# A change to a kernel

A Trainium2 kernel in raw Bass. Each change is traced through the code before it is run; then its result is given, and at the end why.

## The inputs

From the reference program:

~~~python
D_MODEL = 1024
BATCH = 1
SEQ = 512
DEPTH = 2
N_MIXERS = 2
EPS = 1e-6
NEG_INF = -1e30
HG_HEADS = 8
HG_DK = 128
HG_DV = D_MODEL // HG_HEADS
HG_CHUNK = 64
NSA_HEADS = 16
NSA_KV = 4
NSA_GROUP = NSA_HEADS // NSA_KV
NSA_HD = D_MODEL // NSA_HEADS
CMP_LEN = 32
CMP_STRIDE = 16
SEL_LEN = 64
SEL_TOPK = 16
WINDOW = 512
Q_BLOCK = 32
FORCED_SCORE = 1e4
D_FF = 2816
CONV_W = 3
DEPTH_2 = 1
D_MIX = D_MODEL
ATT_WIDTH = D_MIX // 2
POOL_WIDTH = D_MIX - ATT_WIDTH
HEAD_DIM = 64
N_HEADS = ATT_WIDTH // HEAD_DIM
IDX_HEADS = 4
IDX_DIM = 64
IDX_ROPE_DIM = 32
INDEX_TOPK = 256
POOL_WINDOWS = (2, 4, 8, 16)
N_POOL_GROUPS = len(POOL_WINDOWS)
POOL_CH = POOL_WIDTH // N_POOL_GROUPS
ROPE_THETA = 10000.0
NORM_EPS = 1e-6
Q_BLOCK_2 = 128
IN_SPLITS = (ATT_WIDTH, ATT_WIDTH, ATT_WIDTH, IDX_HEADS * IDX_DIM, IDX_DIM, IDX_HEADS, POOL_WIDTH)
IN_COLS = sum(IN_SPLITS)
_drawn_inputs = setup_inputs
def setup_inputs(seed=0):
    out = dict(first_inputs(seed))
    for name, value in second_inputs(seed + 1).items():
        if name != "x":
            out[name + "_2"] = value
    return out
def setup_inputs(seed=0):
    import zlib
    import numpy as np
    out = dict(_drawn_inputs(seed))
    spreads = {}
    factors = {'norm_mix': 4.153,
     'norm_ffn': 4.608,
     'hg_gnorm': 6.855,
     'nsa_cmp_pe': 4.018,
     'ffn_conv_b': 6.146,
     'ffn1_norm_2': 4.722,
     'mix_norm_2': 4.058,
     'q_norm_2': 8.0,
     'k_norm_2': 8.0,
     'ffn2_norm_2': 7.487,
     'pool_scale_2': 2.713}
    for name, (base, spread) in spreads.items():
        noise = np.random.default_rng([zlib.crc32(name.encode()), seed]).standard_normal(out[name].shape)
        drawn = base * np.exp(spread * noise) if base else spread * noise
        out[name] = __import__('jax').numpy.asarray(drawn.astype(out[name].dtype))
    for name, factor in factors.items():
        out[name] = (out[name] * factor).astype(out[name].dtype)
    return out
~~~

## The kernel

This version passes the check below. Parts that the changes do not touch are left out, as marked.

~~~python
import numpy as np
import concourse.bass as bass
import concourse.mybir as mybir
F32 = mybir.dt.float32
F32R = mybir.dt.float32r
I32 = mybir.dt.int32
ALU = mybir.AluOpType
ACT = mybir.ActivationFunctionType
AX = mybir.AxisListType
P = 128
S = 512
D = 1024
KD = D // P
TT = S // P
FF = 2816
KF = FF // P
# ... lines 17 to 20 left out
FIRST = 5
UP_GROUPS = KF // 2
# ... lines 23 to 26 left out
    cols, at = [], {}
    def put(name, a):
        a = np.asarray(a, np.float32).reshape(P, -1)
        at[name] = (sum(c.shape[1] for c in cols), a.shape[1])
# ... lines 31 to 54 left out
class Signal:
    def __init__(self, nc, name, table, found):
        self.sem, self.name, self.n = nc.alloc_semaphore(name), name, 0
        self.table, self.found = table, found
    def up(self, key, by=1):
        self.n += by
        assert (self.name, key) not in self.found, (self.name, key)
        self.found[self.name, key] = self.n
        return self.sem, by
# ... lines 64 to 67 left out
    def at(self, key):
        if not self.table:
            return self.sem, 1
        return self.sem, self.table[self.name, key]
class Lane:
    def __init__(self, e):
        self.e, self.passed = e, {}
    def wait_ge(self, sem, value):
        if self.passed.get(sem.name, 0) < value:
            self.e.wait_ge(sem, value)
            self.passed[sem.name] = value
# ... lines 79 to 84 left out
w_high small_act x_in h_high squared rstd act_evac hg_placed_act hg_turned_kept
head_rstd dsa_exp dsa_kept_act query_high heads_high index_kept relu
w_low mod_unit_added mod_ready small_vec vec_copied x_new scaled h_low dve_evac hg_placed hg_query hg_state head_scaled
nsa_max nsa_rec nsa_kept_vec pe_kept gates_kept c_hidden_bias c_hidden_out c_key_low c_value_kept c_zero_vec c_add c_max c_fac
# ... lines 89 to 95 stand in the diff
silu hid_high
mod_rows mod_rows_kept squares_by_vector final_step hid_scaled pool_mean
first_copied up_part pool_sum feature_made
""".split()
class Kernel:
    def __init__(self, nc, io, const_at, table):
        self.nc, self.io, self.const_at = nc, io, const_at
        self.found = {}
        sem = lambda name: Signal(nc, name, table, self.found)
# ... lines 105 to 111 stand in the diff
        self.phase_landed = sem("phase_landed")
        self.pe, self.act, self.dve, self.pool, self.sp = (Lane(e) for e in (nc.tensor, nc.scalar, nc.vector, nc.gpsimd, nc.sync))
# ... lines 114 to 131 left out
        self.h_hi, self.h_lo = sb("h_hi", [P, KD, S], F32R), sb("h_lo", [P, KD, S], F32R)
# ... lines 133 to 136 left out
        self.m_raw = [sb(f"m_raw{i}", [P, 1024]) for i in range(2)]
        self.m_acc = sb("m_acc", [P, 5, 1024])
        self.mod, self.cvec = sb("mod", [P, 2, 6, KD]), sb("cvec", [P, KD])
# ... lines 140 to 144 left out
        self.mod_rows = sb("mod_rows", [P, 1024], at=self.h_at)
        self.first = [self.m_raw[0][:, :], self.m_raw[1][:, :]] + [self.m_acc[:, k, :] for k in (2, 3, 4)]
# ... lines 147 to 152 left out
        at = ar + 81920 + 5 * 512
# ... lines 154 to 170 left out
        at = [self.m_at]
# ... lines 172 to 215 left out
        self.features_raw = sb("features_raw", [P, KD, S], at=ar + 28672)
# ... lines 217 to 223 left out
        self.gate_raw = sb("gate_raw", [P, 2, S], at=m + 16384)
        self.gate_buf = sb("gate_buf", [P, 2, S], at=m + 8192)
        self.w_hi.append(sb("w_hi2", [P, 1024], F32R, at=m))
        self.w_lo.append(sb("w_lo2", [P, 1024], F32R, at=m + 4096))
        self.scratch = {}
        for tag, base, sq in (("first", ar + 18432, None), ("hg", ar, None), ("ffn_a", ar, ar + 2 * KF * 2048), ("nsa", ar, None)):
# ... lines 230 to 232 left out
        self.sq_sum = {tag: sb(f"sq_sum_{tag}", [P, S], at=ar + ((2 * KF + 2) * 2048 if tag.startswith("ffn") else 7 * 2048))
                       for tag in POOL_SQUARES}
# ... lines 235 to 239 left out
        self.rstd_of = {s: sb(f"rstd_{s}", [P, S], at=ar + 73792 if s == "ffn_c" else m + 14336) for s in ("ffn_b", "ffn_c", "dsa")}
# ... lines 241 to 250 left out
    def vectors(self):
        io, at, used = self.io, {}, [0] * 4
# ... lines 253 to 264 left out
        for layer in range(2):
# ... lines 266 to 269 left out
        io, self.unit = self.io, {}
        self.units, self.loads, self.load_at, self.slot, self.slot_before, self.raw_before = [], [], {}, [], [], []
# ... lines 272 to 274 left out
        def load(key, pieces, slot=None):
# ... lines 276 to 281 left out
        def unit(width, fast=None, slots=SPL):
# ... lines 283 to 350 left out
    def raw(self, u):
# ... lines 352 to 356 left out
    def moving(self, feature, kt):
        if feature.startswith("t"):
            return self.feat[feature][:, kt, 0, :], self.feat[feature][:, kt, 1, :]
        kt, tok = kt + 4 * (feature[1] == "2"), slice(256 * (feature[2] == "2"), 256 * (feature[2] == "2") + 256)
        return self.h_hi[:, kt, tok], self.h_lo[:, kt, tok]
    def cb_of(self, tag, j):
# ... lines 363 to 376 stand in the diff
PRODUCTS = {"p5": ("s1", "t1", "Y"), "p1": ("a11", "b11", "X"), "p7": ("s3", "t3", "Z"), "p6": ("s2", "t2", "W"),
            "p2": ("a12", "b21", "X"), "p4": ("a22", "t4", "Z"), "p3": ("s4", "b22", "Y")}
# ... lines 379 to 396 left out
    first = 4 * ((g + (tag in ("ffn_c", "ffn_d"))) % 2)
    return range(first, first + 4)
OUT_PAIRS = {"hg": (0, 1, 2, 3), "nsa": (0, 1, 2, 3), "dsa": (2, 3, 0, 1)}
DSA_GROUPS = (("index", 1536, 324), ("k", 512, 512), ("q", 0, 512), ("u", 1860, 512), ("v", 1024, 512))
INDEX, KEYS, QUERIES, POOLED, VALUES = range(5)
# ... lines 402 to 405 left out
def norm_order(tag):
    return list(range(KD)) if tag == "first" else [4 * half + n for half in halves_of(tag) for n in range(4)]
# ... lines 408 to 420 left out
def sync_program(K):
    nc, sp = K.nc, K.sp
    def weights(n):
        key, slot, pieces = K.loads[n]
        raw_free(K, sp, key, K.raw_before[n])
        for kk, cols, src in pieces:
            two = K.w_raw[slot][:, :].rearrange("p (kk c) -> p kk c", kk=4 if type(key) is tuple else 2)
# ... lines 428 to 449 left out
def tensor_program(K):
    tensor_start(K)
    tensor_hgrn_in(K)
    tensor_hgrn_mix(K)
# ... lines 454 to 468 stand in the diff
    tensor_stay_busy(K, 7, 7)
    tensor_ffn(K, "ffn_b")
    tensor_ffn(K, "ffn_c")
    tensor_dsa_in(K)
    tensor_dsa_mix(K)
    tensor_ffn(K, "ffn_d")
def tensor_stay_busy(K, count, bank):
    for _ in range(count):
        K.nc.tensor.matmul(K.ps[:, bank, 0:256], K.ones, K.const[:, :], start=True, stop=True)
def tensor_start(K):
# ... lines 479 to 486 left out
    for kt in range(KD):
# ... lines 488 to 496 left out
    tensor_norm_rest(K, "first", 0)
    pe.wait_ge(*K["vec_copied"].at(3))
    for part in range(2):
        pe.wait_ge(*K["mod_ready"].at(("first", 8 * part + 7)))
        tensor_mod_columns(K, (0, part), part, 4 + part)
        tensor_stay_busy(K, 12 if part == 0 else 5, 7)
def tensor_mod_columns(K, part, slot, bank):
    for n in range(KD):
# ... lines 505 to 511 stand in the diff
                                     K.m_acc[:, slot, half * 512:half * 512 + 512], start=True, stop=True)
    ins.then_inc(*K["mod_rows"].up(layer))
def tensor_mod_turn(K, layer, bank):
    K.pe.wait_ge(*K["mod_rows_kept"].at(layer))
    for n in range(KD):
        ins = K.nc.tensor.transpose(K.ps[:, bank + n // 4, n % 4 * P:(n % 4 + 1) * P], K.mod_rows[:, n * P:(n + 1) * P], K.ident)
    ins.then_inc(*K["mod_summed"].up(("turned", layer)))
def tensor_square_sum(K, tag, kt):
    sq, order = K.scratch[tag][0], norm_order(tag)
    src, start = sq[kt % 2], kt == order[0]
    if tag in POOL_SQUARES and kt == order[3]:
        K.pe.wait_ge(*K["squares_added"].at((tag, 3)))
        src, start = K.sq_sum[tag], True
    else:
        K.pe.wait_ge(*K["squared"].at((tag, kt)))
# ... lines 527 to 529 left out
    for kt in norm_order(tag)[first:]:
# ... lines 531 to 536 left out
        ins = K.nc.tensor.matmul(K.ps[:, bank, :], K.ones, total[:, :], start=True, stop=True)
# ... lines 538 to 541 left out
def tensor_unit_products(K, tag, u, items, done=None, midway=None):
    n = 0
    for at, (out, lhsT, rhs, start, stop) in enumerate(items):
        if midway and 2 * at == len(items):
            midway()
        ins = K.nc.tensor.matmul(out, lhsT, rhs, start=start, stop=stop)
# ... lines 548 to 557 left out
def feature_items(K, u, banks, moving=None, count=KD, by_bank=False, first=0):
# ... lines 559 to 561 left out
    order = [(kk, n) for kk in range(2) for n in range(4)]
    for kk, n in sorted(order, key=lambda o: o[1]) if by_bank else order:
        kt, c, out = 2 * u[1] + kk, kk * 512 + n * P, K.ps[:, banks[n], :]
# ... lines 565 to 567 left out
def token_items(K, u, banks, width, by_bank=False, features=None, count=KD):
# ... lines 569 to 571 left out
    order = [(kk, t) for kk in range(2) for t in range(TT)]
    for kk, t in sorted(order, key=lambda o: o[1]) if by_bank else order:
        kt, w = 2 * u[1] + kk, slice(kk * 512, kk * 512 + width)
# ... lines 575 to 578 left out
def hid_items(K, u, n, banks, by_token, by_bank=False):
    items, pair = [], n % UP_GROUPS
    hi, lo, hid_hi, hid_lo = K.hi(u), K.lo(u), K.ring_hi[n % 2], K.ring_lo[n % 2]
    order = [(kk, t) for kk in range(2) for t in range(4)]
# ... lines 583 to 593 left out
def tensor_first_unit(K, h_tag, u0, banks, width=None):
    hi, lo = K.hi(u0), K.lo(u0)
    K.pe.wait_ge(*K["w_low"].at(u0))
    for kt in range(2):
# ... lines 598 to 613 left out
def tensor_group(K, h_tag, u0, banks, width=None, beside=None, tag=None, midway=None, first=False):
# ... lines 615 to 623 left out
        at = (u0 + u, pairs[u])
# ... lines 625 to 736 left out
        for after, fn in ((2, turn), (3, carry), (5, square_sum), (4, output)):
# ... lines 738 to 741 left out
def hgrn_pair(K, p):
    flat = lambda t: t.rearrange("p a t -> p (a t)")
    two = slice(2 * p, 2 * p + 2)
# ... lines 745 to 748 left out
    tile, at = K.decay_at[m] if m else (K.proj[:, 8:16, :].rearrange("p h t -> p (h t)"), 0)
# ... lines 750 to 756 left out
def tensor_out_proj(K, tag):
    pe = K.pe
    pe.wait_ge(*K["mod_ready"].at("mod05"))
# ... lines 760 to 763 left out
def tensor_out_unit(K, tag, i, u):
    gi, pair = HALVES[i], OUT_PAIRS[tag][u]
    at = K.unit[tag + "_out", gi] + u
    K.pe.wait_ge(*K["h_low"].at((tag + "_out", 2 * pair + 1)))
    K.pe.wait_ge(*w_low(K, at))
    def done(n):
        if i and n and tag not in PLAIN:
# ... lines 771 to 776 stand in the diff
    def beside(u):
        if u == 2:
            tensor_plain_sum(K, before)
    def emptied(g):
        if tag in FAST and g >= PLAIN_GROUPS:
# ... lines 782 to 785 left out
        else:
            pe.wait_ge(*K["hid_gated"].at((tag, g, 1)))
            pe.wait_ge(*K["hid_conv"].at((tag, g, 1, 2)))
    for g in range(PLAIN_GROUPS if tag in FAST else UP_GROUPS):
# ... lines 790 to 793 left out
        tensor_group(K, tag, K.unit[tag, g], up_banks(tag, g), beside=beside if before and g == 0 else None,
                     first=g == 0 and not before)
    if tag in FAST:
        tensor_fast_up(K, tag, emptied)
# ... lines 798 to 805 stand in the diff
            pe.wait_ge(*K["w_low"].at(u))
            def done(n, h=h):
                if h and n and tag == "ffn_a":
                    tensor_square_sum(K, tag, norm_order(tag)[n + 2])
            if tag == "ffn_d" and h:
# ... lines 811 to 815 left out
            elif tag == "ffn_d" and h:
                items = token_items(K, (u, pair), banks, 512, by_bank=final, features=(K.hid_hi, K.hid_lo), count=KF)
            else:
                items = feature_items(K, (u, pair), banks, (K.hid_hi, K.hid_lo), KF, by_bank=final)
            tensor_unit_products(K, (tag, half), u, items, done if final else None)
# ... lines 821 to 831 stand in the diff
def tensor_ffn_banks(K, tag, g):
    pe = K.pe
    if tag in PLAIN_BEFORE:
        before = PLAIN_BEFORE[tag]
        pe.wait_ge(*K["x_new"].at((before, norm_order(before)[4 * g + 3])))
        if g:
            pe.wait_ge(*K["rstd"].at((before, "ln")))
            if before == "ffn_b":
                pe.wait_ge(*K["final_step"].at("squares"))
        return
    before = {"ffn_a": "hg", "ffn_b": "nsa"}[tag]
# ... lines 843 to 849 stand in the diff
    if role == "X" and tag not in PLAIN_BEFORE:
        return K["act_evac"].at((tag, "gate", g))
# ... lines 852 to 869 left out
        for kt in range(4):
# ... lines 871 to 880 left out
        kt, c, out = 2 * u[1] + kk, slice(kk * 512, kk * 512 + 48), K.ps[0:48, 4, :]
# ... lines 882 to 1093 left out
            tensor_plain_sum(K, "ffn_c")
# ... lines 1095 to 1207 left out
        ins = K.nc.tensor.transpose(K.ps[:, n, j * P:(j + 1) * P], K.xT[:, half * 4 + j, t * P:(t + 1) * P], K.ident)
# ... lines 1209 to 1233 left out
    if fast is not None and fast[2] in ADDED:
        act.wait_ge(*K["pool_sum"].at((*fast[:2], PRODUCTS[fast[2]][0])))
    elif fast is not None and fast[2] in WEIGHTS_IN:
# ... lines 1237 to 1246 left out
    for tile, first, n, src in K.vec_at.values():
# ... lines 1248 to 1252 left out
    for kt in range(KD):
# ... lines 1254 to 1263 left out
def scalar_squares(K, tag, first, last):
    sq, order = K.scratch[tag][0], norm_order(tag)
    for n in range(first, last):
        kt = order[n]
# ... lines 1268 to 1282 left out
def scalar_norm_apply(K, tag, h_tag, bias, need=None):
# ... lines 1284 to 1286 left out
    for kt in range(KD):
        act.wait_ge(*K["scaled"].at((tag, kt)))
        hi, t = K.h_hi[:, kt, :], nt[kt % 4][:, :]
        K.nc.scalar.activation(hi, t, ACT.Identity, bias=bias(kt)).then_inc(*K["h_high"].up((h_tag, kt)))
# ... lines 1291 to 1294 left out
def scalar_norm(K, tag, h_tag, bias, need=None):
# ... lines 1296 to 1301 left out
    kt = norm_order(tag)[n]
# ... lines 1303 to 1306 left out
def scalar_plain_square(K, tag, n):
    kt = norm_order(tag)[n]
    K.act.wait_ge(*K["x_new"].at((tag, kt)))
    for s in PLAIN_SUMS[tag]:
# ... lines 1311 to 1314 left out
        K.nc.scalar.activation(K.plain_sq[s][n % 2][:, :], K.xT[:, kt, :], ACT.Square,
                               scale=K.v["final_norm"][:, kt:kt + 1] if s == "final" else 1.0).then_inc(*K["squared"].up((s, n)))
# ... lines 1317 to 1321 left out
    ins = nc.scalar.activation(r, K.ps[:, bank, :], ACT.Ln, bias=K.eps, scale=1.0 / D)
    if tag == "ffn_c":
        ins = nc.scalar.activation(K.token_rstd, K.ps[:, bank + 1, 0:TT], ACT.Ln, bias=K.eps, scale=1.0 / D)
    ins.then_inc(*K["rstd"].up((tag, "ln")))
    act.wait_ge(*K["rstd"].at((tag, "ln")))
    ins = nc.scalar.activation(r, r, ACT.Exp, scale=-0.5)
    if tag == "ffn_c":
        ins = nc.scalar.activation(K.token_rstd, K.token_rstd, ACT.Exp, scale=-0.5)
# ... lines 1330 to 1333 left out
        nc.scalar.activation(r, r, ACT.Ln, bias=K.eps, scale=1.0 / D).then_inc(*K["rstd"].up(("final", "ln")))
        act.wait_ge(*K["rstd"].at(("final", "ln")))
        nc.scalar.activation(r, r, ACT.Exp, scale=-0.5).then_inc(*K["rstd"].up("final"))
# ... lines 1337 to 1377 left out
        nc.scalar.activation(hgrn_tiles(K, h)[2], K.ps[:, 2 + h % 2, :], ACT.Square).then_inc(*K["squared"].up(("head", h)))
# ... lines 1379 to 1384 left out
        nc.scalar.activation(r, r, ACT.Exp, scale=-0.5).then_inc(*K["head_rstd"].up(h))
# ... lines 1386 to 1395 left out
        for after, fn in ((2, keep_turned), (5, rstd), (4, square), (6, high)):
# ... lines 1397 to 1430 left out
    K.nc.scalar.add_instruction(mybir.InstLoadActFuncSet(name=K.nc.get_next_instruction_name(), act_func_set_id=LN_EXP, ins=[], outs=[]))
def scalar_mod_rows(K, layer, bank):
# ... lines 1433 to 1442 stand in the diff
        for kt in range(4 * (u - 2), 4 * (u - 2) + 4):
            K.act.wait_ge(*K["x_new"].at((before, kt)))
            K.nc.scalar.activation(K.features_raw[:, kt, :], K.xT[:, kt, :], ACT.Copy, scale=K.plain_gain[before][:, kt:kt + 1]) \
                .then_inc(*K["h_high"].up((tag, "raw", kt)))
    if u >= 4:
        name = ("t1", "t3", "t2", "t4")[u - 4]
        K.act.wait_ge(*K["feature_made"].at((tag, name)))
        K.nc.scalar.activation(K.feat[name][:, :, 0, :], K.feat_raw[name][:, :, 1, :], ACT.Copy).then_inc(*K["h_high"].up((tag, name)))
def scalar_fast_up(K, tag, conv):
    nc, act, order, first = K.nc, K.act, fast_order(), K.unit[tag, PLAIN_GROUPS, "p5"]
    early = slice(0, 256)
    def first_sum(g):
        return K.ps[:, fast_bank(tag, g, "X"), :].rearrange("p (f t) -> p f t", f=2)
    def gate(g):
        act.wait_ge(*(K["up_part"].at((tag, g, "gate2")) if conv is None else K["hid_conv"].at((tag, g, 1, 2))))
        nc.scalar.activation(K.gate_buf[:, :, :], K.gate_buf[:, :, :], ACT.Silu).then_inc(*K["silu"].up((tag, g)))
    def begin_conv(g):
        wt, bias = K.v[f"conv_w{conv}"].rearrange("p (w k) -> p w k", w=3), K.v[f"conv_b{conv}"]
        act.wait_ge(*K["act_evac"].at((tag, "gate", g)))
        act.wait_ge(*K["up_part"].at((tag, g, "gate1")))
        act.wait_ge(*K["hid_gated"].at((tag, g - 1) if g > PLAIN_GROUPS else (tag, g - 1, 1)))
        for j in range(2):
            f = 2 * g + j
            nc.scalar.activation(K.gate_buf[:, j, :], K.gate_raw[:, j, :], ACT.Identity, bias=bias[:, f:f + 1], scale=wt[:, 2, f:f + 1])                 .then_inc(*K["act_evac"].up((tag, "conv", g, j)))
    for n, (g, product) in enumerate(order):
        if 0 < n < len(order) + SPL - 3:
            scalar_split(K, first + n + 3)
        if product == "p1":
            act.wait_ge(*K["unit_multiplied"].at(first + n))
            if g > PLAIN_GROUPS:
                act.wait_ge(*K["up_part"].at((tag, g - 1, "gate1")))
            nc.scalar.activation(K.u2[:, :, :], first_sum(g), ACT.Copy).then_inc(*K["first_copied"].up((tag, g)))
            if conv is not None and g > PLAIN_GROUPS:
                gate(g - 1)
        elif product == "p2" and conv is not None:
            act.wait_ge(*K["unit_multiplied"].at(first + n))
            if g > PLAIN_GROUPS:
                act.wait_ge(*K["hid_conv"].at((tag, g - 1, 1, 2)))
            nc.scalar.activation(K.gate_raw[:, :, early], first_sum(g), ACT.Copy).then_inc(*K["act_evac"].up((tag, "gate", g)))
        elif product == "p3":
            if conv is None:
                gate(g)
            else:
                begin_conv(g)
        if g == UP_GROUPS - 1 and product in ("p7", "p6"):
            scalar_hid_high(K, tag, int(product == "p6"))
    if conv is not None:
        gate(UP_GROUPS - 1)
def scalar_hid_high(K, tag, n):
    pair, act = n % UP_GROUPS, K.act
    if n < 2:
        act.wait_ge(*K["unit_multiplied"].at(K.unit[tag, UP_GROUPS - 1, ("p5", "p7")[n]]))
    else:
        act.wait_ge(*K["unit_multiplied"].at(K.unit[tag, "down"] + n - 2))
    act.wait_ge(*K["hid_gated"].at((tag, pair, 1) if pair < PLAIN_GROUPS else (tag, pair)))
    K.nc.scalar.activation(K.ring_hi[n % 2][:, :, :], K.hid[:, 2 * pair:2 * pair + 2, :], ACT.Copy).then_inc(*K["hid_high"].up((tag, n)))
def scalar_ffn(K, tag, conv=False):
    nc, act = K.nc, K.act
    for g in range(PLAIN_GROUPS if tag in FAST else UP_GROUPS):
        u0 = K.unit[tag, g]
        for u in range(4):
# ... lines 1504 to 1511 stand in the diff
                scalar_features(K, tag, 4 * g + u)
        act.wait_ge(*K["unit_multiplied"].at(u0 + 3))
        if tag in FAST and g == PLAIN_GROUPS - 1:
            scalar_split(K, u0 + 7)
        for j in range(2):
            act.wait_ge(*(K["hid_conv"].at((tag, g, j, 2)) if conv else K["hid_scaled"].at((tag, g, j))))
            nc.scalar.activation(K.cb_of(tag, j), K.cb_of(tag, j), ACT.Silu).then_inc(*K["silu"].up((tag, g, j)))
        for j in range(0 if tag in FAST else 2):
# ... lines 1520 to 1533 stand in the diff
            if tag in PLAIN:
                scalar_plain_high(K, tag, n - UP_GROUPS)
                scalar_plain_square(K, tag, n - UP_GROUPS)
            else:
                scalar_squares(K, tag, n - UP_GROUPS, n - UP_GROUPS + 1)
# ... lines 1539 to 1554 left out
def scalar_nsa_in(K):
# ... lines 1556 to 1584 left out
    nc.scalar.activation(K.c_sig[:, :, 0:31], K.ps[:, 7, 0:124].rearrange("p (a b) -> p a b", a=4), ACT.Sigmoid,
                         bias=K.c_bias[:, 0:1]).then_inc(*K["c_gate"].up(0))
# ... lines 1587 to 1589 left out
        at, w = ROW_AT[t], (t + 1) * P
        sc, j = K.n_p[u % 3][:, at:at + w], u % 3
        act.wait_ge(*K["nsa_max"].at((u, t)))
        nc.scalar.activation(sc, sc, ACT.Exp, bias=K.n_mx[:, j, t:t + 1], scale=-1.0, accum_out=K.n_rs[:, j, t:t + 1]) \
            .then_inc(*K["nsa_exp"].up((u, t)))
    def keep_turned(u, bank):
        at, w = {4: (0, 512), 6: (1024, 256)}[bank]
# ... lines 1597 to 1648 left out
def scalar_dsa_in(K):
# ... lines 1650 to 1673 left out
        nc.scalar.activation(ss, ss, ACT.Ln, bias=K.eps, scale=1.0 / 64).then_inc(*K["head_rstd"].up(("dsa", name, "ln")))
        act.wait_ge(*K["head_rstd"].at(("dsa", name, "ln")))
        nc.scalar.activation(ss, ss, ACT.Exp, scale=-0.5).then_inc(*K["head_rstd"].up(("dsa", name)))
# ... lines 1677 to 1680 left out
    def evac(gi, n):
# ... lines 1682 to 1690 left out
        nc.scalar.activation(dst[:, n, :], K.ps[:, 4 * (gi % 2) + n, 0:width], ACT.Copy,
                             scale=1.0 if gi == POOLED else K.token_rstd[:, n:n + 1]).then_inc(*K["act_evac"].up(("dsa", gi, n)))
# ... lines 1693 to 1725 left out
        at, w = ROW_AT[t], (t + 1) * P
        sc, j = K.d_p[u % 3][:, at:at + w], u % 3
        act.wait_ge(*K["dsa_max"].at((u, t)))
        nc.scalar.activation(sc, sc, ACT.Exp, bias=K.d_mx[:, j, t:t + 1], scale=-1.0, accum_out=K.d_rs[:, j, t:t + 1]) \
            .then_inc(*K["dsa_exp"].up((u, t)))
    def keep_turned(u, bank):
        at, w = {4: (0, 512), 6: (1024, 256)}[bank]
# ... lines 1733 to 1765 left out
def vector_program(K):
    vector_start(K)
    vector_hgrn_in(K)
# ... lines 1769 to 1778 stand in the diff
    vector_out_proj(K, "nsa", lambda kt: K.mod[:, 1, 2, kt:kt + 1])
    vector_norm_apply(K, "nsa", "ffn_b", lambda kt: K.mod[:, 1, 4, kt:kt + 1], lambda kt: K.mod[:, 1, 3, kt:kt + 1], "ms14")
    K.nc.vector.tensor_tensor(K.plain_gain["ffn_b"], K.v["final_norm"], K.v["ffn1_norm_2"], ALU.mult).then_inc(*K["small_vec"].up("gain"))
    vector_ffn(K, "ffn_b", lambda kt: K.mod[:, 1, 5, kt:kt + 1], conv=1)
    vector_ffn(K, "ffn_c", lambda kt: 0.5)
# ... lines 1784 to 1787 left out
def vector_split(K, u):
# ... lines 1789 to 1793 left out
    hi = K.half(K.hi(u), width).bitcast(F32)
    K.nc.vector.tensor_tensor(K.half(K.lo(u), width), K.half(K.raw(u), width), hi, ALU.subtract) \
# ... lines 1796 to 1803 stand in the diff
        dve.wait_ge(*K["mod_unit_added"].at((layer, part, kt - 1)))
        ins = K.nc.vector.scalar_tensor_tensor(acc, raw, c, acc, ALU.mult, ALU.add)
    ins.then_inc(*K["mod_unit_added"].up((layer, part, kt)))
def vector_mod_add(K, layer, part, bank):
    K.dve.wait_ge(*K["mod_summed"].at((layer, part)))
    K.nc.vector.tensor_tensor(K.mod[:, layer, part, :], K.ps[:, bank, 0:KD], K.mod_b[:, layer, part, :], ALU.add) \
        .then_inc(*K["mod_ready"].up(f"mod{layer}{part}"))
def vector_mod_add_turned(K, layer, first, bank):
    K.dve.wait_ge(*K["mod_summed"].at(("turned", layer)))
    turned = K.ps[:, bank:bank + 2, :].rearrange("p b (n c) -> p (b n) c", c=P)
    for j in range(4):
        K.nc.vector.tensor_tensor(K.mod[:, layer, first + j, :], turned[:, :, 32 * j], K.mod_b[:, layer, first + j, :], ALU.add) \
            .then_inc(*K["mod_ready"].up(f"mod{layer}{first + j}"))
def vector_scales(K, layer, part, gain):
    dst = K.mod[:, layer, part, :]
    K.dve.wait_ge(*K["mod_ready"].at(f"mod{layer}{part}"))
    K.nc.vector.scalar_tensor_tensor(dst, dst, 1.0, K.v[gain][:, layer * KD:(layer + 1) * KD], ALU.add, ALU.mult) \
        .then_inc(*K["mod_ready"].up(f"ms{layer}{part}"))
def vector_start(K):
# ... lines 1823 to 1838 left out
    for u in range(2 * KD):
        part, kt, slot = u // KD, u % KD, u % FIRST
        acc, c = K.m_acc[:, part, :], K.cvec[:, kt:kt + 1]
# ... lines 1842 to 1893 left out
def vector_plain_tail(K, tag, gain, unit):
    order = norm_order(tag)
# ... lines 1896 to 1951 left out
def vector_hgrn_mix(K):
# ... lines 1953 to 1991 left out
    def states(h):
# ... lines 1993 to 1997 left out
        for c in range(TT - 1):
            add = K.ps[:, 6, c * P:(c + 1) * P]
# ... lines 2000 to 2069 left out
def vector_features(K, tag, u):
    nc, dve, raw = K.nc, K.dve, K.features_raw
# ... lines 2072 to 2096 left out
def vector_fast_up(K, tag, conv):
    nc, dve, first, before = K.nc, K.dve, K.unit[tag, PLAIN_GROUPS, "p5"], PLAIN_BEFORE.get(tag)
    gate_buf, gate_raw, u2 = K.gate_buf, K.gate_raw, K.u2[:, :, :]
    early, late = slice(0, 256), slice(256, 512)
    part = lambda g, name: K["up_part"].at((tag, g, name))
    made = lambda g, name: K["up_part"].up((tag, g, name))
    two = lambda g: K.hid[:, 2 * g:2 * g + 2, :]
# ... lines 2104 to 2106 left out
    def end_conv(g):
        wt = K.v[f"conv_w{conv}"].rearrange("p (w k) -> p w k", w=3)
# ... lines 2109 to 2118 left out
    order = fast_order()
# ... lines 2120 to 2159 left out
def vector_hid_low(K, tag, n):
    pair, ring = n % UP_GROUPS, n % 2
# ... lines 2162 to 2164 left out
def vector_ffn(K, tag, gain, conv=None):
    nc, dve, cb = K.nc, K.dve, [K.cb_of(tag, j) for j in range(2)]
    before = PLAIN_BEFORE.get(tag)
    if conv is not None:
        wt, bias = K.v[f"conv_w{conv}"].rearrange("p (w k) -> p w k", w=3), K.v[f"conv_b{conv}"]
    for g in range(PLAIN_GROUPS if tag in FAST else UP_GROUPS):
# ... lines 2171 to 2210 left out
        for j in range(2):
# ... lines 2212 to 2214 left out
            nc.vector.tensor_tensor(K.hid[:, 2 * g + j, :] if tag in FAST else cb[j], cb[j], ups[j], ALU.mult).then_inc(*K["hid_gated"].up((tag, g, j)))
        for j in range(0 if tag in FAST else 2):
            hi = K.hid_hi[:, 2 * g + j, :]
            dve.wait_ge(*K["hid_high"].at((tag, g, j)))
            nc.vector.tensor_tensor(K.hid_lo[:, 2 * g + j, :], cb[j], hi.bitcast(F32), ALU.subtract) \
                .then_inc(*K["hid_low"].up((tag, g, j)))
    if tag in FAST:
        vector_fast_up(K, tag, conv)
    down, order = K.unit[tag, "down"], norm_order(tag)
    if tag == "ffn_c":
        dve.wait_ge(*K["x_new"].at(("final", KD - 1)))
    for n in range(KF - 1):
# ... lines 2227 to 2235 stand in the diff
        if tag in PLAIN and 0 <= n - UP_GROUPS < 4:
            vector_plain_low(K, tag, n - UP_GROUPS)
        if tag == "ffn_d" and 2 <= n - UP_GROUPS < 6:
            vector_store(K, n - UP_GROUPS - 2, order[0] // 4)
# ... lines 2240 to 2247 left out
def vector_nsa_in(K):
    nc, dve = K.nc, K.dve
    def clear():
        dve.wait_ge(*K["mod_summed"].at((1, 4)))
# ... lines 2252 to 2389 left out
def vector_dsa_in(K):
    nc, dve = K.nc, K.dve
    rounds = iter([(t, n) for t in (3, 2, 1) for n in range(P // 8)])
    def part(t):
# ... lines 2394 to 2519 left out
def vector_add_by_token(K, t, half, gain):
    x = K.out_tok[:, t, half * 512:(half + 1) * 512]
    K.dve.wait_ge(*(K["unit_multiplied"].at(K.unit["ffn_d", "down"] + KF - 1) if t == TT - 1 else K["feature_sum"].at((("ffn_d", half), t))))
    K.nc.vector.scalar_tensor_tensor(x, K.ps[:, 4 + t, :], gain, x, ALU.mult, ALU.add).then_inc(*K["out_copied"].up((t, half)))
# ... lines 2524 to 2527 left out
def gpsimd_program(K):
    K.pool.wait_ge(*K["mod_ready"].at("mod01"))
    for m in range(5):
        o, w = K.const_at[f"level{m}"]
        K.nc.gpsimd.dma_start(K.c2[f"level{m}"], K.io["const2"][:, o:o + w]).then_inc(*K.levels_landed.more("hg"))
    for m in range(34):
        gpsimd_mod_load(K, m)
        if 13 <= m < 20:
            gpsimd_decay(K, m - 12)
    gpsimd_hgrn_mix(K)
# ... lines 2538 to 2556 stand in the diff
    gpsimd_plain_squares(K, "ffn_c")
    gpsimd_phase(K, "dsa", "ffn_c")
    gpsimd_dsa(K)
    gpsimd_plain_squares(K, "dsa")
    gpsimd_sums(K, "ffn_d")
def gpsimd_features_raw(K, tag):
    K.pool.wait_ge(*K["h_low"].at((tag, KD - 1)))
    for j in range(4):
        two = slice(2 * j, 2 * j + 2)
        K.pool.wait_ge(*K["w_low"].at(K.unit[tag, 0] + min(j + 3, 5)))
        K.nc.gpsimd.tensor_tensor(K.features_raw[:, two, :], K.h_hi[:, two, :].bitcast(F32), K.h_lo[:, two, :].bitcast(F32), ALU.add)             .then_inc(*K["pool_sum"].up((tag, "raw", j)))
def gpsimd_sums(K, tag):
    def add(g, name, block, after, value):
        slot = fast_slot(g, after)
        K.pool.wait_ge(*value)
        out = K.w_raw[slot][:, :].rearrange("p (kk c) -> p kk c", kk=4)
        K.nc.gpsimd.dma_start(out, K.blocks[tag, g, block], accum_op=ALU.add).then_inc(*K.sum_landed[sum_signal(g, after)].up((tag, g, name), 16))
    def landed(g, name):
        return K.raw_landed[fast_slot(g, name)].at((tag, g, name))
    def first(g):
        add(g, "s1", "a22", "chain", landed(g, "chain"))
    def third(g):
        add(g, "s3", "a21", "third", landed(g, "third"))
    def summed(g, product, after):
        chain, block = K.w_raw[fast_slot(g, "chain")][:, :], ADDED[product]
        K.pool.wait_ge(*K.raw_landed[fast_slot(g, block)].at((tag, g, block)))
        K.pool.wait_ge(*K["w_low"].at(K.unit[tag, g, after]))
        K.nc.gpsimd.tensor_tensor(chain, chain, K.w_raw[fast_slot(g, block)][:, :], ALU.add).then_inc(*K["pool_sum"].up((tag, g, PRODUCTS[product][0])))
    first(PLAIN_GROUPS)
    third(PLAIN_GROUPS)
    for g in range(PLAIN_GROUPS, UP_GROUPS):
        summed(g, "p6", "p5")
        if g + 1 < UP_GROUPS:
            first(g + 1)
# ... lines 2591 to 2604 stand in the diff
            sq, total = K.plain_sq[s], K.plain_sum[s][:, :]
            K.pool.wait_ge(*K["squared"].at((s, n)))
            if n > 1:
                K.pool.wait_ge(*K["squares_added"].at((s, n - 1)))
            K.nc.gpsimd.tensor_tensor(total, sq[0][:, :] if n == 1 else total, sq[n % 2][:, :], ALU.add) \
                .then_inc(*K["squares_added"].up((s, n)))
# ... lines 2611 to 2634 stand in the diff
    K.nc.gpsimd.tensor_tensor(decay(K, m, 0, KD).unsqueeze(2), ends(d, 0), ends(d, 1), ALU.mult).then_inc(*K["hg_total"].up(m))
def gpsimd_hgrn_mix(K):
    nc, pool = K.nc, K.pool
# ... lines 2638 to 2665 left out
    for i in range(KD + 6):
# ... lines 2667 to 2669 left out
            key(5, 4 + i)
        if 0 <= i - 6:
            gate(i - 6)
def gpsimd_phase(K, tag, after):
    nc = K.nc
    K.pool.wait_ge(*(K["hid_gated"].at((after, UP_GROUPS - 1)) if after in FAST else K["hid_low"].at((after, UP_GROUPS - 1, 1)) if after in PLAIN else
                     K["x_squares_summed"].at((after, norm_order(after)[-1]))))
    for n in {"nsa": ["dist", "dist_c", "slope", "seen"], "dsa": ["cos", "sin", "cos_i", "sin_i", "tri", "corr"]}[tag]:
        o, w = K.const_at[n]
        nc.gpsimd.dma_start(K.c2[n], K.io["const2"][:, o:o + w]).then_inc(*K.phase_landed.more(tag))
    if tag == "nsa":
        for kv in range(2):
            nc.gpsimd.dma_start(K.w1[:, kv, :, :], K.io["nsa_cmp_w1"][0, kv].rearrange("(m p) h -> p m h", p=P)) \
                .then_inc(*K.phase_landed.more(tag))
            nc.gpsimd.dma_start(K.w2[64 * kv:64 * kv + 64, :], K.io["nsa_cmp_w2"][0, kv]).then_inc(*K.phase_landed.more(tag))
        nc.gpsimd.dma_start(K.pe_rows, K.io["nsa_cmp_pe"][0].rearrange("a l d -> (a l) d")).then_inc(*K.phase_landed.more(tag))
    else:
        nc.gpsimd.dma_start(K.pool_w[:, :, :], K.io["pool_w_2"][0].rearrange("g c d -> c g d")).then_inc(*K.phase_landed.more(tag))
        for n, name in enumerate(("q_norm_2", "k_norm_2")):
            nc.gpsimd.dma_start(K.qk_gain[:, n, :], K.io[name][0].partition_broadcast(P)).then_inc(*K.phase_landed.more(tag))
def gpsimd_nsa(K):
# ... lines 2691 to 2693 left out
    def bias(head):
# ... lines 2695 to 2712 left out
    def scale(u):
# ... lines 2714 to 2753 left out
def gpsimd_dsa(K):
# ... lines 2755 to 2778 left out
    def scale(u):
# ... lines 2780 to 2823 left out
_OUT = (1, S, D)
def kernel(**inputs):
# ... lines 2826 to 2831 left out
    def build(counts):
        nc = bacc.Bacc("TRN2", target_bir_lowering=False, num_devices=1)
        io = {}
        for n, a in arrays.items():
            io[n] = nc.dram_tensor("in_" + n, a.shape, mybir.dt.from_np(a.dtype), kind="ExternalInput").ap()
        io["out"] = nc.dram_tensor("out", _OUT, F32, kind="ExternalOutput").ap()
# ... lines 2838 to 2842 left out
~~~

## The check

Each version is built for the chip and then run in the instruction-level simulator with its race detector on. The run must end, and the outputs must be finite and agree with the reference within bounds. A version can fail by a data race, a semaphore race, a deadlock, NaN or inf, wrong values, a read of memory that it has not written, or a refusal by the build. The simulator fills memory that was never written with NaN and refuses most reads of bytes that still belong to an earlier tile.

## Change 1, to the kernel above

~~~diff
--- before.py
+++ after.py
@@ -89,7 +89,7 @@
 dsa_max dsa_rec dsa_kept_vec head_summed
 heads_low index_acc topk_max topk_out masked rotated_v tables_v pool_corrected pooled out_copied x_by_token x_by_token_kept
 hid_conv hid_gated hid_low
-mod_unit_by_pool mod_unit_times_c squares_added
+squares_added
 nsa_bias nsa_scaled key_twice c_zero c_bias c_less c_scaled
 w_low_pool dsa_scaled
 hg_key hg_total gated_g rotated_q rotated_k pool_step
@@ -105,7 +105,7 @@
         self.sig = {n: sem(n) for n in SIGNALS}
         self.raw_landed = [sem(f"raw_landed{i}") for i in range(RAW + MORE_RAW)]
         self.sum_landed = [sem(f"sum_landed{i}") for i in range(4)]
-        self.mod_landed = [sem(f"mod_landed{i}") for i in range(2)]
+        self.mod_landed = [sem(f"mod_landed{i}") for i in range(3)]
         self.first_landed = [sem(f"first_landed{i}") for i in range(FIRST)]
         self.first_rows_landed, self.rows_landed, self.x_landed = sem("first_rows_landed"), sem("rows_landed"), sem("x_landed")
         self.levels_landed, self.out_stored = sem("levels_landed"), sem("out_stored")
@@ -363,14 +363,25 @@
         return self.gate_buf[:, j, :] if tag in FAST else self.cb[j][:, :]
     def half(self, t, width):
         return t[:, :].rearrange("p (a b) -> p a b", a=2)[:, :, 0:width]
-MOD_BY_VECTOR = 40
-MOD_BESIDE = [(0, 2, 0), (0, 3, 1), (0, 4, 2), (0, 5, 3), (1, 5, 0), (1, 0, 0), (1, 1, 1), (1, 2, 2), (1, 3, 3), (1, 4, 4)]
+MODS_HG, MODS_A = 40, 72
+def mod_signal(m):
+    return m % 3 if MODS_HG <= m < MODS_A else m % 2
+def mod_buffer(K, m):
+    if m >= MODS_A:
+        return K.m_acc[:, 2 + m % 2, :]
+    return (K.m_raw[0][:, :], K.m_raw[1][:, :], K.m_acc[:, 4, :])[mod_signal(m)]
+def mods_beside(tag, n):
+    if tag == "ffn_a":
+        first = MODS_HG + n + (n + 1) // 2
+        return range(first, min(first + 1 + (n + 1) % 2, MODS_A))
+    return range(MODS_A + n, MODS_A + n + 1) if tag == "ffn_b" and n < KD else ()
+MOD_BESIDE = [(0, 2, 0), (0, 3, 1), (0, 4, 2), (0, 5, 3), (1, 0, 0), (1, 1, 0), (1, 2, 1), (1, 3, 2), (1, 4, 3), (1, 5, 4)]
 POOL_SQUARES = ("hg", "ffn_a", "nsa")
 HALVES = (1, 0)
 PLAIN = {"ffn_b": "ffn_c", "ffn_c": "dsa_in", "dsa": "ffn_d"}
 PLAIN_BEFORE = {h_tag: tag for tag, h_tag in PLAIN.items()}
 PLAIN_SUMS = {"ffn_b": ("ffn_b", "final"), "ffn_c": ("ffn_c",), "dsa": ("dsa",)}
-FAST = ("ffn_b", "ffn_c", "ffn_d")
+FAST = ("ffn_a", "ffn_b", "ffn_c", "ffn_d")
 PLAIN_GROUPS = 2
 MORE_RAW = 6
 FAST_SPL = 3
@@ -454,15 +465,16 @@
     tensor_out_proj(K, "hg")
     tensor_norm_rest(K, "hg", 6)
     K.pe.wait_ge(*K["x_new"].at(("hg", 7)))
-    K.pe.wait_ge(*K["mod_unit_added"].at((1, 5, KD - 1)))
-    tensor_mod_columns(K, (1, 5), 0, 5)
+    K.pe.wait_ge(*K["mod_unit_added"].at((1, 0, KD - 1)))
+    tensor_mod_columns(K, (1, 0), 0, 5)
     tensor_stay_busy(K, 4, 7)
     tensor_ffn(K, "ffn_a")
     tensor_norm_rest(K, "ffn_a", 6)
-    K.pe.wait_ge(*K["mod_unit_by_pool"].at((1, 4, KD - 1)))
     K.pe.wait_ge(*K["x_new"].at(("ffn_a", 7)))
-    tensor_mod_columns(K, (1, 4), 4, 6)
-    tensor_stay_busy(K, 4, 3)
+    for part in (2, 3, 4):
+        K.pe.wait_ge(*K["mod_unit_added"].at((1, part, KD - 1)))
+        tensor_mod_columns(K, (1, part), part - 1, part + 3)
+    tensor_stay_busy(K, 1, 3)
     tensor_nsa_in(K)
     tensor_nsa_mix(K)
     tensor_norm_rest(K, "nsa", 6)
@@ -505,7 +517,7 @@
         ins = K.nc.tensor.matmul(K.ps[:, bank, n:n + 1], K.m_acc[:, slot, n * P:(n + 1) * P], K.ones[:, 0:1], start=True, stop=True)
     ins.then_inc(*K["mod_summed"].up(part))
 def tensor_mod_rows(K, layer, bank):
-    K.pe.wait_ge(*(K["mod_unit_by_pool"].at((1, 3, KD - 1)) if layer else K["mod_unit_added"].at((0, 5, KD - 1))))
+    K.pe.wait_ge(*K["mod_unit_added"].at((0, 5, KD - 1)))
     for half in range(2):
         for slot in range(4):
             ins = K.nc.tensor.matmul(K.ps[32 * slot:32 * slot + 32, bank + half, :], K.ones[:, 0:32],
@@ -771,6 +783,7 @@
             tensor_square_sum(K, tag, norm_order(tag)[n + 2])
     items = feature_items(K, (at, pair), range(4 * gi, 4 * gi + 4), by_bank=u == 3, first=2 * OUT_PAIRS[tag][0])
     tensor_unit_products(K, (tag, gi), at, items, done if u == 3 else None)
+MOD_AMID = {"ffn_a": (1, 0), "ffn_b": (5, 4)}
 def tensor_ffn(K, tag):
     pe = K.pe
     before = PLAIN_BEFORE.get(tag)
@@ -798,8 +811,8 @@
     for h, half in enumerate(halves_of(tag)):
         banks = range(4 * half, 4 * half + 4)
         emptied(UP_GROUPS - 2 + h)
-        if tag == "ffn_a" and h:
-            pe.wait_ge(*K["mod_ready"].at("mod13"))
+        if tag in MOD_AMID and h:
+            pe.wait_ge(*K["mod_ready"].at("mod1%d" % MOD_AMID[tag][0]))
         for pair in range(UP_GROUPS):
             u, final = K.unit[tag, "down"] + h * UP_GROUPS + pair, pair == UP_GROUPS - 1
             pe.wait_ge(*K["hid_low"].at((tag, h * UP_GROUPS + pair) if tag in FAST else (tag, pair, 1)))
@@ -821,11 +834,11 @@
             if tag == "ffn_d" and h == 0 and pair == 4:
                 emptied(UP_GROUPS - 1)
                 tensor_x_by_token(K, halves_of(tag)[1])
-            if tag == "ffn_a" and h == 0 and pair == 4:
+            if tag in MOD_AMID and h == 0 and pair == 8:
+                part, slot = MOD_AMID[tag]
                 emptied(UP_GROUPS - 1)
-                tensor_mod_rows(K, 1, 0)
-            elif tag == "ffn_a" and h == 0 and pair == 7:
-                tensor_mod_turn(K, 1, 2)
+                pe.wait_ge(*K["mod_unit_added"].at((1, part, KD - 1)))
+                tensor_mod_columns(K, (1, part), slot, 0)
             if h and 1 <= pair < 5:
                 if tag == "ffn_d":
                     tensor_store(K, pair - 1, halves_of(tag)[0])
@@ -843,7 +856,7 @@
     if g == 0:
         pe.wait_ge(*K["rstd"].at((before, "ln")))
     elif tag == "ffn_a":
-        pe.wait_ge(*K["mod_ready"].at("mod15"))
+        pe.wait_ge(*K["mod_ready"].at("mod10"))
     pe.wait_ge(*K["x_new"].at((before, 3)))
 FREED_BY = {"X": "gate0", "Y": "gate1", "Z": "up0", "W": "u2"}
 def fast_freed(K, tag, g, role):
@@ -1433,10 +1446,6 @@
     K.act.wait_ge(*K["mod_rows"].at(layer))
     K.nc.scalar.activation(K.mod_rows[:, :], K.ps[:, bank:bank + 2, :].rearrange("p b c -> p (b c)"), ACT.Copy) \
         .then_inc(*K["mod_rows_kept"].up(layer))
-def scalar_mod_unit(K, m):
-    raw, kt = K.m_raw[m % 2][:, :], m % KD
-    K.act.wait_ge(*K.mod_landed[m % 2].at(m))
-    K.nc.scalar.activation(raw, raw, ACT.Copy, scale=K.cvec[:, kt:kt + 1]).then_inc(*K["mod_unit_times_c"].up(m))
 def scalar_features(K, tag, u):
     before = PLAIN_BEFORE.get(tag)
     if before and 2 <= u < 4:
@@ -1504,8 +1513,6 @@
             scalar_split(K, u0 + u + 2)
             if tag in FAST and (g, u) == (PLAIN_GROUPS - 1, 3):
                 scalar_split(K, u0 + 6)
-            if tag == "ffn_a" and g < 10:
-                scalar_mod_unit(K, MOD_BY_VECTOR + 4 * g + u)
             if g == 0 and u == 2 and tag in PLAIN_BEFORE:
                 scalar_plain_rstd(K, PLAIN_BEFORE[tag])
             if tag in FAST:
@@ -1520,14 +1527,12 @@
             act.wait_ge(*K["hid_gated"].at((tag, g, j)))
             nc.scalar.activation(K.hid_hi[:, 2 * g + j, :], K.cb[j][:, :], ACT.Copy).then_inc(*K["hid_high"].up((tag, g, j)))
     if tag in FAST:
-        scalar_fast_up(K, tag, 1 if conv else None)
+        scalar_fast_up(K, tag, {"ffn_a": 0, "ffn_b": 1}.get(tag))
     down = K.unit[tag, "down"]
     for n in range(KF - 1):
         scalar_split(K, down + n + 2)
         if tag in FAST and n + 2 < KF:
             scalar_hid_high(K, tag, n + 2)
-        if tag == "ffn_a" and n == 5:
-            scalar_mod_rows(K, 1, 0)
         if tag == "ffn_d" and 5 <= n < 9:
             scalar_x_by_token(K, n - 5, halves_of(tag)[1])
         if tag != "ffn_d" and 0 <= n - UP_GROUPS < 4:
@@ -1769,10 +1774,11 @@
     vector_hgrn_mix(K)
     vector_out_proj(K, "hg", lambda kt: K.mod[:, 0, 2, kt:kt + 1], 4)
     vector_norm_apply(K, "hg", "ffn_a", lambda kt: K.mod[:, 0, 4, kt:kt + 1], lambda kt: K.mod[:, 0, 3, kt:kt + 1], "ms04")
-    vector_mod_add(K, 1, 5, 5)
+    vector_mod_add(K, 1, 0, 5)
     vector_ffn(K, "ffn_a", lambda kt: K.mod[:, 0, 5, kt:kt + 1], conv=0)
     vector_norm_apply(K, "ffn_a", "nsa_in", lambda kt: K.mod[:, 1, 1, kt:kt + 1], lambda kt: K.mod[:, 1, 0, kt:kt + 1], "ms11")
-    vector_mod_add(K, 1, 4, 6)
+    for part in (2, 3, 4):
+        vector_mod_add(K, 1, part, part + 3)
     vector_scales(K, 1, 4, "norm_ffn")
     vector_nsa_in(K)
     vector_nsa_mix(K)
@@ -1796,8 +1802,8 @@
         .then_inc(*K["w_low"].up(u))
 def vector_mod_unit(K, m):
     dve, (layer, part, slot), kt = K.dve, MOD_BESIDE[m // KD], m % KD
-    raw, acc, c = K.m_raw[m % 2][:, :], K.m_acc[:, slot, :], K.cvec[:, kt:kt + 1]
-    dve.wait_ge(*K.mod_landed[m % 2].at(m))
+    raw, acc, c = mod_buffer(K, m), K.m_acc[:, slot, :], K.cvec[:, kt:kt + 1]
+    dve.wait_ge(*K.mod_landed[mod_signal(m)].at(m))
     if kt == 0:
         ins = K.nc.vector.tensor_scalar(acc, raw, c, None, ALU.mult)
     else:
@@ -2227,9 +2233,12 @@
         vector_split(K, down + n + 2)
         if tag in FAST and n + 2 < KF:
             vector_hid_low(K, tag, n + 2)
-        if tag == "ffn_a" and n == 8:
-            vector_mod_add_turned(K, 1, 0, 2)
-            vector_scales(K, 1, 1, "norm_mix")
+        for m in mods_beside(tag, n):
+            vector_mod_unit(K, m)
+        if tag in MOD_AMID and n == 9:
+            vector_mod_add(K, 1, MOD_AMID[tag][0], 0)
+            if tag == "ffn_a":
+                vector_scales(K, 1, 1, "norm_mix")
         if n == UP_GROUPS:
             for kt in order[:4]:
                 vector_add_to_x(K, tag, kt, gain)
@@ -2538,19 +2547,24 @@
     for m in range(34, 39):
         gpsimd_mod_load(K, m)
     gpsimd_squares(K, "hg")
-    for m in range(39, 42):
+    gpsimd_mod_load(K, 39)
+    gpsimd_features_raw(K, "ffn_a")
+    gpsimd_sums(K, "ffn_a")
+    for m in range(MODS_HG, MODS_HG + 20):
         gpsimd_mod_load(K, m)
-    for m in range(MOD_BY_VECTOR, 80):
-        gpsimd_mod_unit(K, m)
-        if m + 2 < 80:
-            gpsimd_mod_load(K, m + 2)
-    gpsimd_squares(K, "ffn_a")
+    for n in range(1, 4):
+        gpsimd_square(K, "ffn_a", n)
+        for m in range(MODS_HG + 18 + 2 * n, MODS_HG + 20 + 2 * n):
+            gpsimd_mod_load(K, m)
+    for m in range(MODS_HG + 26, MODS_A):
+        gpsimd_mod_load(K, m)
     gpsimd_phase(K, "nsa", "ffn_a")
     gpsimd_nsa(K)
     gpsimd_squares(K, "nsa")
-    if "ffn_b" in FAST:
-        gpsimd_features_raw(K, "ffn_b")
-        gpsimd_sums(K, "ffn_b")
+    gpsimd_features_raw(K, "ffn_b")
+    gpsimd_sums(K, "ffn_b")
+    for m in range(MODS_A, 80):
+        gpsimd_mod_load(K, m)
     gpsimd_plain_squares(K, "ffn_b")
     if "ffn_c" in FAST:
         gpsimd_sums(K, "ffn_c")
@@ -2591,14 +2605,16 @@
         summed(g, "p3", "p6")
         if g + 1 < UP_GROUPS:
             third(g + 1)
+def gpsimd_square(K, tag, n):
+    sq, acc, order = K.scratch[tag][0], K.sq_sum[tag], norm_order(tag)
+    K.pool.wait_ge(*K["squared"].at((tag, order[n])))
+    if n > 1:
+        K.pool.wait_ge(*K["squares_added"].at((tag, n - 1)))
+    K.nc.gpsimd.tensor_tensor(acc[:, :], sq[0][:, :] if n == 1 else acc[:, :], sq[n % 2][:, :], ALU.add) \
+        .then_inc(*K["squares_added"].up((tag, n)))
 def gpsimd_squares(K, tag):
-    sq, acc, order = K.scratch[tag][0], K.sq_sum[tag], norm_order(tag)
     for n in range(1, 4):
-        K.pool.wait_ge(*K["squared"].at((tag, order[n])))
-        if n > 1:
-            K.pool.wait_ge(*K["squares_added"].at((tag, n - 1)))
-        K.nc.gpsimd.tensor_tensor(acc[:, :], sq[0][:, :] if n == 1 else acc[:, :], sq[n % 2][:, :], ALU.add) \
-            .then_inc(*K["squares_added"].up((tag, n)))
+        gpsimd_square(K, tag, n)
 def gpsimd_plain_squares(K, tag):
     for n in range(1, 4):
         for s in PLAIN_SUMS[tag]:
@@ -2611,24 +2627,16 @@
 def gpsimd_mod_load(K, m):
     layer, part, slot = MOD_BESIDE[m // KD]
     kt = m % KD
-    if m >= 2:
-        before = MOD_BESIDE[(m - 2) // KD]
-        K.pool.wait_ge(*K["mod_unit_added" if m - 2 < MOD_BY_VECTOR else "mod_unit_by_pool"].at((before[0], before[1], (m - 2) % KD)))
-    K.nc.gpsimd.dma_start(K.m_raw[m % 2][:, :], K.io["ada_w"][layer, kt * P:(kt + 1) * P, part * D:(part + 1) * D]) \
-        .then_inc(*K.mod_landed[m % 2].up(m, 16))
-def gpsimd_mod_unit(K, m):
-    pool, (layer, part, slot), kt = K.pool, MOD_BESIDE[m // KD], m % KD
-    raw, acc = K.m_raw[m % 2][:, :], K.m_acc[:, slot, :]
-    pool.wait_ge(*K["mod_unit_times_c"].at(m))
-    if kt == 0:
-        pool.wait_ge(*K["mod_rows"].at(0))
-        if slot == 0:
-            pool.wait_ge(*K["mod_summed"].at((1, 5)))
-        ins = K.nc.gpsimd.tensor_copy(acc, raw)
-    else:
-        pool.wait_ge(*K["mod_unit_by_pool"].at((layer, part, kt - 1)))
-        ins = K.nc.gpsimd.tensor_tensor(acc, acc, raw, ALU.add)
-    ins.then_inc(*K["mod_unit_by_pool"].up((layer, part, kt)))
+    started, ahead = (0, 2) if m < MODS_HG else (MODS_HG, 3) if m < MODS_A else (MODS_A, 2)
+    if m - ahead >= started:
+        before = MOD_BESIDE[(m - ahead) // KD]
+        K.pool.wait_ge(*K["mod_unit_added"].at((before[0], before[1], (m - ahead) % KD)))
+    elif started:
+        tag = "ffn_a" if m < MODS_A else "ffn_b"
+        K.pool.wait_ge(*K["unit_multiplied"].at(K.unit[tag, "down"] - 1))
+        K.pool.wait_ge(*K["hid_gated"].at((tag, UP_GROUPS - 1)))
+    K.nc.gpsimd.dma_start(mod_buffer(K, m), K.io["ada_w"][layer, kt * P:(kt + 1) * P, part * D:(part + 1) * D]) \
+        .then_inc(*K.mod_landed[mod_signal(m)].up(m, 16))
 def gpsimd_decay(K, m):
     K.pool.wait_ge(*(K["hg_total"].at(m - 1) if m > 1 else K["small_vec"].at(("f", KD - 1))))
     d = decay(K, m - 1, 0, KD)
~~~

### Trace

1. The hunks, in order.
 - Signals: `mod_unit_by_pool` and `mod_unit_times_c` are dropped, and `mod_landed` grows to 3.
 - New `mod_signal`, `mod_buffer` and `mods_beside`; `MOD_BESIDE` is reordered; `FAST` gains `ffn_a`.
 - PE: columns (1,0) go to bank 5. After `ffn_a`, parts 2, 3, 4 from slots 1, 2, 3 go to banks 5, 6, 7. `tensor_mod_rows` waits only for layer 0.
 - `tensor_ffn`: `MOD_AMID` columns go to bank 0 after pair 8, with a wait at h=1.
 - `tensor_ffn_banks`: the key becomes `mod10`.
 - ACT: `scalar_mod_unit` and the layer 1 rows are removed, and the conv index is passed by tag.
 - DVE: mod units run inside the down loop, with adds at n=9.
 - Pool: features and sums for `ffn_a`, loads 40 to 79, squares interleaved with loads, `gpsimd_mod_unit` removed.
 - Indirectly, every `in FAST` test changes its branch for `ffn_a`.

2. Does `mods_beside` cover 40 to 71 once each? KF is 22, so n runs 0 to 20. n=0 gives 40, 41; n=1 gives 42; n=2 gives 43, 44; n=10 gives 55, 56; n=20 gives first=70 and 70, 71. The total is 11*2+10=32. For `ffn_b`, n=0..7 gives 72..79. Coverage is exact.

3. Slots. m=32..39 is (1,0) in slot 0, and PE reads it before `tensor_ffn(ffn_a)`. DVE passes `vector_mod_add(K, 1, 0, 5)`, which waits for `mod_summed`, before m=40 writes slot 0. Parts 1, 2, 3, 4 fill slots 0, 1, 2, 3, and PE reads `part - 1` = 1, 2, 3, which matches. Slot 4 is the third landing buffer for m%3==2 and becomes the accumulator only at m=72. Slots 2 and 3 are landing buffers for m>=72, loaded after the `ffn_b` up phase. No slot is reused early.

4. Landing buffers against the fast up phase. If `m` is the start of `m_raw`, `w_hi2` and `w_lo2` lie on `m_raw`, `gate_buf` at m+8192 on slot 0 and `gate_raw` at m+16384 on slot 2. Loads 40, 41, 42 wait for `unit_multiplied` at down-1 and `hid_gated` of group 10. The third weight slot and the gates are then finished. Later loads wait for `mod_unit_added` of m-3, the same buffer's reader. The DMA completes by 16, and each of the three signals has one transfer in flight, so a wait cannot be filled by another load.

5. Can Pool deadlock between squares and loads? Load 59 waits for unit 56, done at DVE n=10. `gpsimd_square(1)` waits for the square of `order[1]`, ACT n=12, which needs `x_new` from DVE n=11. DVE n=12 consumes 58 and 59, already issued. DVE n=13 needs 60, issued after square 1. Loads 62 and 63 wait for 59 and 60, and DVE n=14 needs 61 and 62. Square 3 needs ACT n=14, and DVE n=16 needs 64 and 65, issued after it. ACT n=14 depends on unit down+14, whose low half DVE split at n=12. No cycle appears.

6. PE amid the down phase. Pair 8 of h=0 waits for (1,1,7), which is m=47, done at n=4. Bank 0 is emptied by `emptied(UP_GROUPS - 1)`, since group 10 of `ffn_a` and `ffn_b` uses banks 0 to 3. DVE n=9 reads bank 0 after `mod_summed`, and h=1 waits for `mod11` or `mod15` before writing banks 0 to 3. Unit down+11 is split at n=9 before that add. For `ffn_b`, m=79 is done at n=7 and the gain is first used at n=11. This holds.

7. Conv index: `conv is None` and `conv is not None` treat 0 correctly, and `K.v[f"conv_w{conv}"]` names conv_w0.

8. Banks 5, 6, 7 for parts 2, 3, 4. The `x_new` 7 wait shows banks 4 to 7 evacuated, if the adds go in the order 4..7. The last argument of `tensor_norm_rest` is the first index, so 6 is no bank. The square-sum bank and the first waits of `tensor_nsa_in` are left out. A wait for `mod14` there would cover the other parts, as DVE adds them earlier in order. Not decided by printed lines.

9. Indirect branch: `gpsimd_phase(K, "nsa", "ffn_a")`. Before, the branch taken was `K["x_squares_summed"].at((after, norm_order(after)[-1]))`, after every down product and square sum. Now `ffn_a` is in `FAST`, so the wait is only `hid_gated` of group 10, which DVE issues before its own down loop. What else holds Pool back? The last load, m=71, waits for unit 68, done at DVE n=18. At that point ACT and DVE have still to read `K.hid` pair 10 for n=21, PE has still to read `ring_hi` and `ring_lo` for units 20 and 21, and the squares of the second half are not made: they use the scratch based at `ar + 2 * KF * 2048`.

10. The phase then issues DMAs into `K.c2["dist"]`, `dist_c`, `slope`, `seen`, `K.w1`, `K.w2` and `K.pe_rows`. Do these bytes overlap live ones? Their addresses are left out. The old wait was the one that ended all use of the ffn hid tiles and square scratch. The fast branch was written for `ffn_c` into `dsa`, whose constants are a different list. Nothing else orders these DMAs with the last hid, ring and square accesses.

11. The same holds for the `m` region, where an allocation counter starts with `at = [self.m_at]`. Slots 1, 2, 3 used to be free once the layer 1 rows were made, and only slot 4 lived until columns (1,4). Now slots 1 to 3 live until PE columns after the norm, and DVE is still adding into slot 3 for units 69 to 71 when the phase starts. Any nsa buffer placed there and not guarded, as `clear()` is by `mod_summed` (1,4), would collide. The placement is not printed.

12. Weighing. The counts, slots, landing signals, bank 0 and Pool's order all hold, and no deadlock was found. The most exposed access is the nsa phase DMA of step 9, whose closing wait moved from the end of the square sums to the end of the up phase, with step 11 adding longer-lived accumulators. The forecast is a data race, held with moderate confidence because the addresses are not printed.

Verdict before the run: it fails with a data race (chance of passing: 45 in 100).

### Result

The version failed with a data race.

~~~text
RaceCondition: Single-core race (core 0)
WRITE(c2_dist_223) without proper synchronization with prior op READ(sq_ffn_a1_184) which is Pool instruction #171, but this WRITE is only synchronized with Pool instructions through #168. The current op is SDMA packets on SWDGE queue 0 (qPoolDynamic) engines 0,1,2,3,4,5,6,7,8,9,10,11,12,13,14,15 (#95 on engine 0).
Prior Instruction I-23175 :  PL TensorTensor wait:S[squares_added]>=5 out=[dt.float32@sq_sum_ffn_a_198_set:[[512, 128], [1, 512]]] in=[dt.float32@sq_sum_ffn_a_198_set:[[512, 128], [1, 512]], dt.float32@sq_ffn_a1_184_set:[[512, 128], [1, 512]]] op=AluOpType.add  update:S[squares_added]++1
Current Instruction I-23192 :  PL DMACopy out=[dt.float32@c2_dist_223_set:[[512, 128], [1, 512]]] in=[dt.float32@in_const2_set+896:[[2528, 128], [1, 512]]] queue=qPoolDynamic mode=Copy oob_is_err=True cce_op=AluOpType.bypass single_packet=False ant_dge_precooked=False  update:S[phase_landed]+=16
~~~

## Trying a fix

Step 9 found this: with `ffn_a` in `FAST`, the phase waits only for `hid_gated`. Pool instruction #171, waiting for `squares_added` 5, is square 3, whose read of `sq_ffn_a1` is not known complete when the `dist` DMA is issued; ordering stops at #168. Step 11's slots 1 to 3 need `mod_summed` (1,4) too.

~~~diff
--- before.py
+++ after.py
@@ -2681,6 +2681,8 @@
 def gpsimd_phase(K, tag, after):
     nc = K.nc
-    K.pool.wait_ge(*(K["hid_gated"].at((after, UP_GROUPS - 1)) if after in FAST else K["hid_low"].at((after, UP_GROUPS - 1, 1)) if after in PLAIN else
+    K.pool.wait_ge(*(K["hid_gated"].at((after, UP_GROUPS - 1)) if after in FAST and after in PLAIN else K["hid_low"].at((after, UP_GROUPS - 1, 1)) if after in PLAIN else
                      K["x_squares_summed"].at((after, norm_order(after)[-1]))))
+    if tag == "nsa":
+        K.pool.wait_ge(*K["mod_summed"].at((1, 4)))
     for n in {"nsa": ["dist", "dist_c", "slope", "seen"], "dsa": ["cos", "sin", "cos_i", "sin_i", "tri", "corr"]}[tag]:
         o, w = K.const_at[n]
~~~

The nsa phase again waits for the last `ffn_a` square sum, which PE makes after `squares_added` 3, so square 3 has read its source. The `mod_summed` wait holds Pool until PE has read slots 1 to 3. All loads up to 71 and the `ffn_a` squares are issued before these waits, so no cycle is visible, and `ffn_c` keeps its branch. The risk is a second fault hidden so far, in unprinted addresses or in banks 5 to 7. Chance of passing: 70 in 100.

The patched version passed the check.

The run confirms that the restored `x_squares_summed` wait, together with the `mod_summed` wait, passes; it was not run on a chip. The branch change cures the reported fault. "Step 11's slots 1 to 3 need `mod_summed` (1,4) too" is a guess at left-out addresses: the message shows no such need. It adds order, giving up overlap of the nsa DMAs with PE's column products.

## Why change 1 failed

Completion on the Pool queue gates what waits on the semaphore and does not hold back the next instruction, as the Trainium skill says of Pool instructions; for the race detector, issuing a later DMA there does not by itself order it after them. `tensor_square_sum` waits for `squares_added` (tag, 3), and before the change the phase waited for the last PE sum behind it.

A chip would likely be harmed: the second-half squares do not yet exist when the last load is issued, and they can overwrite `dist`.

The trace in hindsight. Step 9 decided it. It named the second-half squares and the last hid and ring accesses as exposed, but not the pair reported, Pool's own n=3 addition, which reads the same scratch. The result settles step 10's doubt for `dist` against the square scratch; the other constants stay open. Steps 10 and 11 rested on left-out addresses, and step 8 on left-out first waits of `tensor_nsa_in`. Step 11's possible collision in the `m` region was not reported. The patched version's first wait puts the phase DMAs behind the square sums, hence behind the last mod units too. PE's column reads come later still, and its second wait covers them, so its pass does not settle whether step 11's collision exists.

To carry over. When a name joins a list such as `FAST`, evaluate every membership test on it for that name. Where the branch selects a wait, compare what the old wait implied about the buffers that the next DMA overwrites.
